# A change to a kernel

A Trainium2 kernel in raw Bass. Each change is traced through the code before it is run; then its result is given, and at the end why.

## The inputs

From the reference program:

~~~python
D_MODEL = 1024
BATCH = 1
SEQ = 512
DEPTH = 2
RW_HEADS = 8
RW_HEAD_DIM = 64
RW_W = RW_HEADS * RW_HEAD_DIM
DECAY_LORA = 64
ICLR_LORA = 64
GATE_LORA = 128
LNX_EPS = 64e-5
RW_COLS = 3 * RW_W + DECAY_LORA + ICLR_LORA + GATE_LORA
POOL_GROUPS = 4
POOL_W = 512
POOL_GW = POOL_W // POOL_GROUPS
POOL_WINDOWS = (2, 4, 8, 16)
POOL_MAXW = 16
CONV_W = 512
CONV_K = 3
ATT_HQ = 8
ATT_HKV = 2
ATT_G = ATT_HQ // ATT_HKV
ATT_HD = 64
ATT_WINDOW = 128
ATT_BLOCK = 128
ROPE_THETA = 10000.0
ATT_COLS = (ATT_HQ + 2 * ATT_HKV) * ATT_HD
N_BRANCH = 4
GATE_COLS = N_BRANCH * D_MODEL
IN_COLS = RW_COLS + POOL_W + 3 * CONV_W + ATT_COLS + GATE_COLS
IN_SPLITS = (RW_COLS, RW_COLS + POOL_W, RW_COLS + POOL_W + 3 * CONV_W, RW_COLS + POOL_W + 3 * CONV_W + ATT_COLS)
D_FF = ((8 * D_MODEL // 3 + 255) // 256) * 256
NORM_EPS = 1e-6
kernel_name = 'hybrid_gated_parallel_block'
~~~

The reference program's inputs, by name, type and shape:

~~~text
x: float32 [1, 512, 1024]
positions: int32 [1, 512]
norm1_g: float32 [2, 1024]
w_in: float32 [2, 1024, 8704]
shift_mu: float32 [2, 1792]
w_decay_up: float32 [2, 64, 512]
w0: float32 [2, 512]
a_up: float32 [2, 64, 512]
a0: float32 [2, 512]
g_up: float32 [2, 128, 512]
k_k: float32 [2, 512]
k_a: float32 [2, 512]
r_k: float32 [2, 8, 64]
lnx_g: float32 [2, 512]
lnx_b: float32 [2, 512]
w_rwkv_out: float32 [2, 512, 1024]
pool_w: float32 [2, 4, 128, 128]
pool_scale: float32 [2, 512]
w_pool_out: float32 [2, 512, 1024]
conv_w: float32 [2, 3, 512]
w_conv_out: float32 [2, 512, 1024]
q_norm_g: float32 [2, 64]
k_norm_g: float32 [2, 64]
sinks: float32 [2, 8]
w_attn_out: float32 [2, 512, 1024]
w_o: float32 [2, 1024, 1024]
norm2_g: float32 [2, 1024]
w_ffn_gate: float32 [2, 1024, 2816]
w_ffn_up: float32 [2, 1024, 2816]
w_ffn_down: float32 [2, 2816, 1024]
~~~

## The kernel

This version passes the check below. Parts that the changes do not touch are left out, as marked.

~~~python
from contextlib import ExitStack
import math
import concourse.bass as bass
from concourse import mybir
F32 = mybir.dt.float32
F32R = mybir.dt.float32r
I32 = mybir.dt.int32
U8 = mybir.dt.uint8
ACT = mybir.ActivationFunctionType
ALU = mybir.AluOpType
AX = mybir.AxisListType.X
LAYERS = 2
SEQ = 512
D_MODEL = 1024
KT = D_MODEL // 128
# ... lines 16 to 28 left out
FT = D_FF // 128
# ... lines 30 to 34 left out
CB = 4
# ... lines 36 to 44 left out
C_WO = C_SCAN + C_BRANCH
C_FFN = C_WO + KT * KT // CB
# ... lines 47 to 51 left out
ACCS = 4
# ... lines 53 to 59 left out
T_WO = T_OUT_A + KT
T_FFN = T_WO + KT
# ... lines 62 to 76 left out
CONST_COLS = _c
# ... lines 78 to 82 left out
MASK_COLS = _c
def hybrid_gated_parallel_block(nc, x_dram, pos_dram, w_dram, params_dram, consts_dram, masks_dram, out_dram):
# ... lines 85 to 88 left out
    with ExitStack() as ctx:
        at = [(nc.sbuf_base + 63) // 64 * 64]
        def place(name, shape, dt, offset=None):
            size = mybir.dt.size(dt)
            for n in shape[1:]:
                size *= n
            if offset is None:
                offset = at[0]
                at[0] += (size + 63) // 64 * 64
            assert offset + size <= nc.sbuf_usable_end, (name, offset + size)
            return nc.alloc_sbuf_tensor_at(name, list(shape), dt, offset=offset)
        xT = place("xT", [128, KT, SEQ], F32)
        yd_hi = place("yd_hi", [128, 4, SEQ], F32R, at[0] - KT * SEQ * 4)
        yd_lo = place("yd_lo", [128, 4, SEQ], F32R, at[0] - KT * SEQ * 2)
        consts = place("consts", [128, CONST_COLS], F32)
        masks = place("masks", [128, MASK_COLS], U8)
        params = place("params", [128, PARAM_COLS], F32)
        cosT = place("cosT", [128, SEQ], F32)
        sinT = place("sinT", [128, SEQ], F32)
        raw = place("raw", [128, RING, CB * 128], F32)
        w_hi = place("w_hi", [128, RING, CB * 128], F32R)
        w_lo = place("w_lo", [128, RING, CB * 128], F32R)
# ... lines 111 to 116 stand in the diff
        wcl = place("wcl", [128, 4, 2], F32)
        stat = place("stat", [128, 64], F32)
        one_minus_ka = place("one_minus_ka", [128, 4], F32)
        rstd = place("rstd", [128, SEQ], F32)
        U = at[0]
        KB = 1024
        workA = place("workA", [128, 32, 512], F32, U)
        y2_hi = place("y2_hi", [128, 2, 4, SEQ], F32R, U + 64 * KB)
        y2_lo = place("y2_lo", [128, 2, 4, SEQ], F32R, U + 80 * KB)
        yraw = place("yraw", [128, 4, SEQ], F32, U)
        workR = place("workR", [128, 44, 512], F32, U + 8 * KB)
        g_bonus = place("g_bonus", [128, 2, 4, SEQ], F32, U + 16 * KB)
# ... lines 129 to 139 left out
        aux = [ctx.enter_context(nc.psum_tensor(f"aux{i}", [128, 512], F32)) for i in range(4)]
        def con(name, w=None):
            c = CON[name]
            return consts[:, c:c + (w or 128)]
# ... lines 144 to 152 left out
        def W(i, n=512, off=0):
            return workA[:, :, :].rearrange("p s n -> p (s n)")[:, i * 512 + off:i * 512 + off + n]
        def R(i, n=512):
            return workR[:, :, :].rearrange("p s n -> p (s n)")[:, i * 512:i * 512 + n]
        def sems(names, prefix=""):
            made = {n: ctx.enter_context(nc.semaphore(prefix + n)) for n in names.split()}
# ... lines 159 to 168 stand in the diff
            "st_A st_R st_B st_K st_V st_G st_bonus "
            "cs_ready y_full y_hi_ready y_ready pool_raw pool_mm qraw_ready qsq_ready qssq_done qvar_ready "
# ... lines 171 to 173 left out
        S, scan_sems = sems(
# ... lines 175 to 179 left out
        class Step:
            def __init__(self, eng, sem):
                self.eng, self.sem, self.n = eng, sem, 0
            def __call__(self, ins, by=1):
                ins.then_inc(self.sem, by)
                self.n += by
                self.eng.wait_ge(self.sem, self.n)
        def last_chunk(tile):
            if tile < PROJ_TILES:
                return max(2 * tile + 2, 2 * ACCS)
            if T_MIX_A <= tile < T_OUT_A:
                return C_SCAN + 2 * (tile - T_MIX_A) + 2
            if T_OUT_A <= tile < T_WO:
                return C_SCAN + 2 * KT + (tile - T_OUT_A) + 1
            if tile < T_MIX_A:
                g, second = divmod(tile - T_MIX, 2)
                return C_PROJ + C_GROUP * g + 2 + second
            if tile < T_FFN:
                return C_WO + 2 * (tile - T_WO) + 2
# ... lines 199 to 217 stand in the diff
            dve.reciprocal(rstd[:, :], rstd[:, :]).then_inc(D["rstd"], 1)
            dve.wait_ge(D["rstd"], i + 1)
        def h_act(act, i, hf):
            for k in range(KT):
                act.wait_ge(L["h_full"], i * KT + k + 1)
                act.activation(h_hi[:, k, :], hf[k % 2], ACT.Copy).then_inc(L["h_hi_ready"], 1)
        def h_dve(dve, i, gain, hf):
            def low(k):
                dve.wait_ge(L["h_hi_ready"], i * KT + k + 1)
                dve.tensor_tensor(h_lo[:, k, :], hf[k % 2], h_hi[:, k, :].bitcast(F32), ALU.subtract)\
                    .then_inc(L["h_ready"], 1)
            for k in range(KT):
                if k >= 2:
                    dve.wait_ge(L["h_ready"], i * KT + k - 1)
                dve.scalar_tensor_tensor(hf[k % 2], xT[:, k, :], par(gain, k), rstd[:, :], ALU.mult, ALU.mult)\
                    .then_inc(L["h_full"], 1)
                if k >= 1:
                    low(k - 1)
            low(KT - 1)
        def first_tiles_pe(pe, chunk0, i):
            for k in range(KT):
                pe.wait_ge(L["split_ready"], chunk0 + k + 1)
                pe.wait_ge(L["h_ready"], i * KT + k + 1)
                hi, lo = h_rhs[k]
                for t in range(ACCS):
                    wh, wl = (w[:, k % RING, t * 128:t * 128 + 128] for w in (w_hi, w_lo))
# ... lines 244 to 249 stand in the diff
                c, b = divmod(first + k, CB)
                slot = (slot0 + c) % RING
# ... lines 252 to 256 left out
                pe.matmul(bank[:, :], wh, hi, start=(k == 0), stop=False)
                pe.matmul(bank[:, :], wh, lo, start=False, stop=False)
# ... lines 259 to 264 stand in the diff
            act.wait_ge(L["acc_free"], tile - 2)
            act.activation(sg, acc[bank0][:, :], ACT.Sigmoid).then_inc(L["gate_sig"], 1)
        def group_dve(dve, n, tile, bank0, done, sg, tmp, out, first):
            dve.wait_ge(L["chunk_done"], done)
# ... lines 269 to 272 left out
            if not first:
                dve.wait_ge(L["acc_free"], tile + 2)
                dve.tensor_tensor(out, out, tmp, ALU.add).then_inc(L["mixed_ready"], 1)
# ... lines 276 to 285 left out
        def split_chunks(pool, c0, c1, parts):
            def split(s, loaded, free, done):
                if loaded is not None:
                    pool.wait_ge(L[f"raw{s}"], loaded)
                if free is not None:
                    pool.wait_ge(L["chunk_done"], free)
                pool.tensor_tensor(w_hi[:, s, :], raw[:, s, :], con("ones", 1).broadcast_to([128, CB * 128]), ALU.mult).then_inc(L["split_hi"], 1)
                pool.wait_ge(L["split_hi"], done)
# ... lines 294 to 299 left out
                    split(s, r * 16 + 16 * (1 - parts), r * RING + (s - RING + 1), r * RING + (s + 1))
# ... lines 301 to 327 stand in the diff
                c3 = 2 * math.pi - c1 - c2
                big = 1.5 * 2.0 ** 23
                for i, shift in ((3, 0.0), (4, 0.25)):
                    step(dve.tensor_scalar(W(5), W(2), 1 / (2 * math.pi), shift, ALU.mult, ALU.add))
                    step(dve.tensor_scalar(W(5), W(5), big, None, ALU.add))
                    step(dve.tensor_scalar(W(5), W(5), -big, None, ALU.add))
                    step(dve.scalar_tensor_tensor(W(i), W(5), -c1, W(2), ALU.mult, ALU.add))
                    step(dve.scalar_tensor_tensor(W(i), W(5), -c2, W(i), ALU.mult, ALU.add))
                    step(dve.scalar_tensor_tensor(W(i), W(5), -c3, W(i), ALU.mult, ALU.add))
# ... lines 337 to 347 stand in the diff
                act.activation(cosT[:, :], W(4), ACT.Sin)
        GB = R(0, 2048).rearrange("p (g j w t) -> p g j w t", g=2, j=4, w=2)
        GK = R(4, 2048).rearrange("p (g j w t) -> p g j w t", g=2, j=4, w=2)
        per_head = lambda i: R(i, 1024).rearrange("p (g j t) -> p g j t", g=2, j=4)
        M, MT, MAin, nMA = (per_head(i) for i in (8, 10, 14, 16))
        X = [per_head(12), per_head(38)]
# ... lines 354 to 377 left out
        with nc.Fori(0, LAYERS) as layer:
            with nc.Block() as block:
                HF = [W(3), W(4)]
# ... lines 381 to 402 left out
                def _(sp):
                    sp.dma_start(x_keep, xT[:, :, :]).then_inc(L["x_kept"], 16)
# ... lines 405 to 409 left out
                    sp.wait_ge(L["chunk_done"], C_BRANCH_B)
# ... lines 411 to 419 left out
                def _(pool):
                    split_chunks(pool, 0, C_SCAN, 1)
                @block.tensor
                def _(pe):
                    def proj(tile):
                        pe.wait_ge(L["acc_free"], tile - ACCS + 1)
# ... lines 426 to 445 left out
                    def rk_sum(j):
                        pe.wait_ge(L["rk_ready"], j + 1)
                        pe.matmul(aux[0][:, :], con("same_head"), rk_, start=True, stop=True).then_inc(L["rk_done"], 1)
# ... lines 449 to 468 left out
                    def q_ssq(i):
                        pe.wait_ge(L["qsq_ready"], i + 1)
                        pe.matmul(aux[2][:, :], con("same_head"), qsq, start=True, stop=True).then_inc(L["qssq_done"], 1)
                    def q_rot(i):
# ... lines 473 to 475 left out
                        pe.matmul(aux[3][:, :], con("rot"), qraw[i % 3], start=True, stop=True).then_inc(L["rot_done"], 1)
# ... lines 477 to 488 left out
                    def gate(n):
                        tile = T_MIX + 2 * n
                        pe.wait_ge(L["acc_free"], tile - ACCS + 1)
                        blocks_pe(pe, acc[tile % ACCS], 0, h_rhs, C_PROJ + C_GROUP * n, C_GROUP * n % RING)
                    def output(n):
                        tile = T_MIX + 2 * n + 1
                        pe.wait_ge(L["acc_free"], tile - ACCS + 1)
# ... lines 496 to 505 left out
                    for b in range(TT):
                        mm = pe.transpose(aux[0][:, b * 128:b * 128 + 128], qraw[5 % 3][:, b * 128:b * 128 + 128],
                                          con("eye"))
                    mm.then_inc(L["v_turned"], 1)
# ... lines 510 to 514 left out
                    for n in range(8):
                        b, jj = divmod(n, 2)
                        for tj in range(2):
                            for pr in range(2):
                                rows = slice(64 * pr, 64 * pr + 64)
                                keys = kA if pr == jj else kB
                                mm = pe.matmul(aux[pr][:, tj * 256:tj * 256 + 256],
# ... lines 522 to 527 stand in the diff
                        pe.wait_ge(L["probs_ready"], n + 1)
                        if n >= 1:
                            pe.wait_ge(L["yd_ready"], n)
                        for pr in range(2):
                            for s in range(4):
                                mm = pe.transpose(aux[2 + pr][:, s * 128:s * 128 + 128],
                                                  probs[n % 2][:, pr * 512 + s * 128:pr * 512 + s * 128 + 128],
                                                  con("eye"))
# ... lines 536 to 541 stand in the diff
                        for pr in range(2):
                            for tj in range(2):
                                for blk in range(2):
                                    src = pr * 512 + tj * 256 + blk * 128
                                    mm = pe.matmul(aux[2][64 * pr:64 * pr + 64, tj * 128:tj * 128 + 128],
                                                   vtok[:, b + blk, 64 * jj:64 * jj + 64], pT[:, src:src + 128],
                                                   start=(blk == 0), stop=(blk == 1))
                        mm.then_inc(L["pv_done"], 1)
                @block.scalar
# ... lines 551 to 557 stand in the diff
                            act.wait_ge(L["vstep"], n + 2)
                        else:
                            act.wait_ge(L["acc_free"], shifted[n - 3] + 1)
                        act.activation(praw[n % 3][:, 1:513], acc[tile % ACCS][:, :], ACT.Copy)\
# ... lines 562 to 577 left out
                    for j in range(4):
# ... lines 579 to 602 left out
                        act.activation(Cs, acc[(t + 3) % ACCS][:, :], ACT.Copy).then_inc(L["cs_ready"], 1)
# ... lines 604 to 607 left out
                    def q_raw(i, tile):
# ... lines 609 to 611 left out
                        act.activation(qraw[i % 3], acc[tile % ACCS][:, :], ACT.Copy).then_inc(L["qraw_ready"], 1)
                    for i in range(4):
# ... lines 614 to 620 left out
                        act.activation(pbuf[:, 16:528], acc[(t + 1) % ACCS][:, :], ACT.Copy).then_inc(L["pool_raw"], 1)
# ... lines 622 to 626 left out
                    def gate(n):
                        t = T_MIX + 2 * n
                        group_act(act, n + 1, t, t % ACCS, last_chunk(t), sgA[n % 2])
# ... lines 630 to 636 left out
                    gate(1)
                    for n in range(8):
                        b, jj = divmod(n, 2)
                        act.wait_ge(L["negmax_ready"], n + 1)
                        for s in range(4):
                            act.activation(probs[n % 2][:, s * 256:s * 256 + 256], probs[n % 2][:, s * 256:s * 256 + 256],
# ... lines 643 to 655 stand in the diff
                            act.wait_ge(L["x_kept"], 16)
                        act.activation(yd_hi[:, 2 * jj:2 * jj + 2, b * 128:b * 128 + 128],
# ... lines 658 to 660 left out
                        act.wait_ge(L[f"st_{name}"], 64)
                @block.vector
# ... lines 663 to 677 stand in the diff
                        step(dve.tensor_tensor(d_, p[:, 0:512], p[:, 1:513], ALU.subtract))
                        free(dve.scalar_tensor_tensor(out, d_, par("mu", row_order[tile]), p[:, 1:513],
                                                      ALU.mult, ALU.add))
# ... lines 681 to 685 left out
                    def conv_in(j):
                        t = T_JOINT + 6 * j + 3
                        done(t + 1)
                        dve.wait_ge(L["cs_ready"], j + 1)
                        free(dve.tensor_tensor(cu[:, 2:514], Cs, acc[(t + 1) % ACCS][:, :], ALU.mult), 2)
                    def conv_out(j):
# ... lines 692 to 699 left out
                        dve.tensor_tensor(yf[j % 2], ct, acc[(t + 2) % ACCS][:, :], ALU.mult).then_inc(L["y_full"], 1)
# ... lines 701 to 781 left out
                    def q_turn(i):
# ... lines 783 to 786 left out
                        dve.tensor_tensor(out, qcos, qrst, ALU.add).then_inc(L["qk_ready"], 1)
# ... lines 788 to 807 left out
                    def mix_in(n):
                        t = T_MIX + 2 * n
                        group_dve(dve, n + 1, t, t % ACCS, last_chunk(t + 1), sgA[n % 2], tmpA, mixed[:, n % 8, :],
                                  n < 8)
                    sinks = params[:, COL["sinks"]:COL["sinks"] + 8].rearrange("p (j q) -> p q j", q=2)
                    mix_in(0)
                    for n in range(8):
# ... lines 815 to 817 left out
                        bias = con("bias" if b else "bias_first", 256).unsqueeze(1).broadcast_to([128, 2, 256])
                        for pr in range(2):
                            step(dve.scalar_tensor_tensor(
                                P[:, pr * 512:pr * 512 + 512].rearrange("p (t n) -> p t n", t=2),
                                aux[pr][:, :].rearrange("p (t n) -> p t n", t=2), 0.125, bias, ALU.mult, ALU.add))
                        step(dve.tensor_reduce(stat[:, 0:4], P.rearrange("p (h n) -> p h n", h=4), AX, ALU.max))
                        sk = sinks[:, :, 2 * jj:2 * jj + 2]
                        m4 = stat[:, 0:4].rearrange("p (q t) -> p q t", q=2)
                        step(dve.tensor_tensor(m4, m4, sk, ALU.max))
# ... lines 827 to 833 stand in the diff
                        p4 = P.rearrange("p (h n) -> p h n", h=4)
                        dve.tensor_tensor(p4, p4, stat[:, 8:12].unsqueeze(2).broadcast_to([128, 4, 256]), ALU.mult)\
                            .then_inc(L["probs_ready"], 1)
                        dve.wait_ge(L["turned"], n + 1)
# ... lines 838 to 845 stand in the diff
                                          aux[2][:, 0:256].rearrange("p (t n) -> p t n", t=2),
                                          yd_hi[:, 2 * jj:2 * jj + 2, tok].bitcast(F32), ALU.subtract)\
                            .then_inc(L["yd_ready"], 1)
            with nc.Fori(0, TT) as tt:
                with nc.Block() as block:
                    @block.sync
                    def _(sp):
# ... lines 853 to 871 left out
                    def _(pool):
# ... lines 873 to 877 left out
                            pool.tensor_tensor(w_hi[:, s, :], raw[:, s, :], con("ones", 1).broadcast_to([128, CB * 128]),
                                               ALU.mult).then_inc(S["step_hi"], 1)
# ... lines 880 to 899 left out
                    def _(pe):
                        filled = [0]
                        def fill(n):
                            for i in range(filled[0], filled[0] + n):
# ... lines 904 to 912 left out
                                mm = pe.matmul(bank[:, :], wl, hi, start=False, stop=(k in (KT - 1, KT + 3)))
                                if b == CB - 1:
                                    mm.then_inc(S["step_chunk"], 1)
                            filled[0] += n
                        for i, src in enumerate((AR[:, :, 0, :], Bf, Kf, Vf)):
                            for j in range(4):
                                mm = pe.transpose(bank4(aux[i])[:, j, :], src[:, j, :], con("eye"))
                            mm.then_inc(S["turned4"], 1)
                        free = ("tokA_ready", "tokB_ready", "tokK_ready", "tokV_ready")
                        def gram(src, sem, done):
                            for g in range(2):
                                for i in range(2):
                                    b = 2 * g + i
                                    done(b)
                                    for j in range(2 * i, 2 * i + 2):
                                        mm = pe.matmul(aux[b][:, (j % 2) * 256:(j % 2) * 256 + 256], src[rows(g), j, :],
                                                       AR[rows(g), j, :, :].rearrange("p w t -> p (w t)"),
                                                       start=True, stop=True)
                                    mm.then_inc(S[sem], 1)
# ... lines 932 to 935 left out
                        for g in range(2):
                            pe.wait_ge(S["base_ready"], g + 1)
                            pe.wait_ge(S["gramK_ready"], 2 * g + 1)
                            for j in range(4):
                                mm = pe.transpose(bank4(aux[2 * g])[:, j, :], MT[:, g, j, :], con("eye"))
                            mm.then_inc(S["base_turned"], 1)
                        pe.wait_ge(S["gramK_ready"], 4)
                        for g in range(2):
                            for j in range(4):
                                mm = pe.matmul(aux[1][:, (4 * g + j) * 64:(4 * g + j) * 64 + 64], GK[:, g, j, 0, :],
                                               Vtok[:, j, g, :], start=True, stop=True)
                        mm.then_inc(S["tkv_done"], 1)
                        fill(1)
                        last = len(LEVELS) - 1
                        for l in range(len(LEVELS)):
                            for g in range(2):
# ... lines 952 to 955 left out
                                for j in range(4):
                                    mm = pe.matmul(packed(aux[2 * g], l, 0)[:, j], GB[:, g, j, 0, :],
                                                   half1(M[:, g, j, :], l, 0), start=True, stop=True)
                                mm.then_inc(S["lx"], 1)
# ... lines 960 to 962 left out
                            for g in range(2):
                                pe.wait_ge(S["lx_ready"], 2 * l + g + 1)
                                for j in range(4):
# ... lines 966 to 968 left out
                                    mm = pe.matmul(packed(aux[2 * g + 1], l, 1)[:, j], X[l % 2][:, g, j, :],
                                                   half1(MT[:, g, j, :], l, 1), start=True, stop=True)
                                mm.then_inc(S["lm"], 1)
                        fill(1)
                        for g in range(2):
                            pe.wait_ge(S["lm_ready"], 4 * last + g + 1)
                            for j in range(4):
                                mm = pe.matmul(bank4(aux[2 * g])[:, j, :], MT[:, g, j, :], MAin[:, g, j, :],
                                               start=True, stop=True)
                            mm.then_inc(S["ma_done"], 1)
# ... lines 979 to 981 left out
                        for g in range(2):
                            for j in range(4):
                                mm = pe.matmul(bank4(aux[0])[rows(g), j, :], nMA[:, g, j, 0:64],
                                               Bblk[:, j, g].rearrange("p c n -> p (c n)"), start=True, stop=True)
                        mm.then_inc(S["pt_mm"], 1)
                        for g in range(2):
                            for j in range(4):
                                mm = pe.matmul(bank4(aux[1])[rows(g), j, :], nMA[:, g, j, 0:64], GB[:, g, j, 1, :],
                                               start=True, stop=True)
                        mm.then_inc(S["reff_mm"], 1)
                        fill(1)
                        pe.wait_ge(S["blk2_ready"], 4)
                        for g in range(2):
                            for j in range(4):
                                pe.matmul(bank4(aux[2])[rows(g), j, :], Ktok[:, j, g, :],
                                          Vblk[:, j, g].rearrange("p c n -> p (c n)"), start=True, stop=False)
                                mm = pe.matmul(bank4(aux[2])[rows(g), j, :], Btok[:, j, g, :],
                                               nMTblk[:, j, g].rearrange("p c n -> p (c n)"), start=False, stop=True)
                        mm.then_inc(S["q_mm"], 1)
                        def advance(c, bank):
                            for g in range(2):
                                for j in range(4):
                                    mm = pe.matmul(bank[rows(g), j * 64:j * 64 + 64], PT[rows(g), j, c, :],
                                                   state[rows(g), c, j, :], start=True, stop=True)
                            mm.then_inc(S["s_mm"], 1)
# ... lines 1007 to 1013 left out
                        for g in range(2):
                            for j in range(4):
# ... lines 1016 to 1018 left out
                                for c in range(2):
                                    mm = pe.matmul(bank4(aux[3])[rows(g), j, 64 * c:64 * c + 64], state[rows(g), c, j, :],
                                                   R_eff[rows(g), j, 64 * c:64 * c + 64], start=False, stop=(c == 1))
                        mm.then_inc(S["y_mm"], 1)
                        assert filled[0] == C_STEP * CB
                    @block.scalar
                    def _(act):
# ... lines 1026 to 1059 left out
                    def _(dve):
# ... lines 1061 to 1100 left out
                        def mix_in(i):
                            dve.wait_ge(S["step_sig"], i + 1)
                            dve.wait_ge(S["step_chunk"], 3 * i + 3)
                            step(dve.tensor_tensor(tmpS, sgS[i], acc[2 * i + 1][:, :], ALU.mult))
                            step(dve.tensor_tensor(mixed_out(i), mixed_out(i), tmpS, ALU.add))
# ... lines 1106 to 1127 left out
                        for c in range(2):
# ... lines 1129 to 1135 left out
                            dve.tensor_tensor(state[:, 1 - c], part, Qs[:, :, c, :], ALU.add).then_inc(S["s_ready"], 1)
                nc.all_engine_barrier(sems_to_clear=scan_sems)
            with nc.Block() as block:
                HF = [tmpN[:, 0, :], tmpN[:, 1, :]]
# ... lines 1140 to 1143 left out
                def _(sp):
# ... lines 1145 to 1150 left out
                    sp.dma_start(xT[:, :, :], x_keep).then_inc(L["x_back"], 16)
                    load_chunks(sp, first, C_SCAN + 2 * RING, C_FFN + 4 * RING)
                    sp.wait_ge(L["h_ready"], 2 * KT)
                    sp.dma_start(params[:, :], params_dram[bass.ds(layer + 1, 1)].rearrange("a p n -> (a p) n"))\
                        .then_inc(L["param_next"], 16)
# ... lines 1156 to 1159 left out
                    sp.wait_ge(L["param_next"], 16)
                @block.gpsimd
                def _(pool):
                    split_chunks(pool, C_SCAN, C_END, 2)
                @block.tensor
                def _(pe):
                    def gate(m):
                        if m >= ACCS:
                            pe.wait_ge(L["gate_sig"], GROUPS + m - ACCS + 1)
                        blocks_pe(pe, acc[m % ACCS], 0, h_rhs, C_SCAN + 2 * m, 2 * m)
# ... lines 1170 to 1177 left out
                    for m in range(1, KT):
                        gate(m)
                    for m in range(KT):
                        if m < ACCS:
                            pe.wait_ge(L["gate_sig"], GROUPS + ACCS + m + 1)
                        else:
                            pe.wait_ge(L["acc_free"], T_MIX_A + 2 * (m - ACCS + 1))
                        blocks_pe(pe, acc[m % ACCS], 0, [(ya_hi[:, k, :], ya_lo[:, k, :]) for k in range(4)],
                                  C_OUT_A + m, m, L["ya_ready"] if m == 0 else None)
                    for m in range(KT):
# ... lines 1188 to 1196 stand in the diff
                        for i in range(4):
                            pe.wait_ge(L["acc_free"], it * 4 + (T_FFN + i - ACCS + 1))
                            blocks_pe(pe, acc[i], 0, h_rhs, it * 8 + (C_FFN + 2 * i), 2 * i)
                    for m in range(KT):
# ... lines 1201 to 1209 stand in the diff
                        act.wait_ge(L["chunk_done"], last_chunk(T_MIX_A + m))
                        act.activation(gate_a[:, m, :], acc[m % ACCS][:, :], ACT.Sigmoid).then_inc(L["gate_sig"], 1)
# ... lines 1212 to 1214 left out
                    gate(0)
# ... lines 1216 to 1218 left out
                    for m in range(1, KT):
                        gate(m)
# ... lines 1221 to 1224 left out
                    for m in range(KT):
                        act.wait_ge(L["mixed_ready"], KT + m + 1)
# ... lines 1227 to 1250 stand in the diff
                    step = Step(dve, L["astep"])
                    for j in range(4):
                        y = yraw[:, j, :]
                        dve.wait_ge(L["ymean_mm"], j + 1)
                        dve.scalar_tensor_tensor(y, aux[j][:, :], -1.0 / 64, y, ALU.mult, ALU.add)\
# ... lines 1256 to 1258 left out
                    for j in range(4):
                        dve.wait_ge(L["yvar_mm"], j + 1)
                        dve.tensor_scalar(tmpY[:, j, :], aux[j][:, :], 1.0 / 64, LNX_EPS, ALU.mult, ALU.add)\
# ... lines 1262 to 1278 left out
                    for m in range(KT):
                        dve.wait_ge(L["chunk_done"], last_chunk(T_OUT_A + m))
                        dve.wait_ge(L["gate_sig"], GROUPS + m + 1)
                        dve.tensor_tensor(gate_a[:, m, :], gate_a[:, m, :], acc[m % ACCS][:, :], ALU.mult)\
                            .then_inc(L["acc_free"], 2)
                        dve.wait_ge(L["acc_free"], T_MIX_A + 2 * m + 2)
                        dve.tensor_tensor(mixed[:, m, :], mixed[:, m, :], gate_a[:, m, :], ALU.add)\
                            .then_inc(L["mixed_ready"], 1)
                        if m >= 1:
                            low(m - 1)
# ... lines 1289 to 1294 stand in the diff
                    root_dve(dve, L, 0)
                    dve.wait_ge(L["acc_free"], T_FFN)
                    h_dve(dve, 1, "norm2", HF)
                    def hidden(it, done):
                        for i in range(2):
# ... lines 1300 to 1306 stand in the diff
                            f = bass.ds(it * 2 + i, 1)
                            dve.tensor_tensor(hid_lo[:, f, :].rearrange("p a n -> p (a n)"), tF[i],
# ... lines 1309 to 1318 stand in the diff
                    root_dve(dve, L, 1)
            nc.all_engine_barrier(sems_to_clear=layer_sems)
        with nc.Block() as block:
            @block.sync
            def _(sp):
                sp.dma_start(out_dram, xT[:, :, :]).then_inc(setup["out_stored"], 16)
                sp.wait_ge(setup["out_stored"], 16)
def tile_blocks(w, rows, cols):
    L = w.shape[0]
    return w.reshape(L, rows, 128, cols, 128).transpose(0, 3, 1, 2, 4)
def weight_stream(inp):
# ... lines 1330 to 1343 left out
    gate, up = (tile_blocks(inp[n], KT, FT) for n in ("w_ffn_gate", "w_ffn_up"))
# ... lines 1345 to 1349 left out
    L, n = s.shape[:2]
# ... lines 1351 to 1355 left out
    L = inp["x"].shape[0] and inp["w_in"].shape[0]
# ... lines 1357 to 1414 left out
~~~

## The check

Each version is built for the chip and then run in the instruction-level simulator with its race detector on. The run must end, and the outputs must be finite and agree with the reference within bounds. A version can fail by a data race, a semaphore race, a deadlock, NaN or inf, wrong values, a read of memory that it has not written, or a refusal by the build. The simulator fills memory that was never written with NaN and refuses most reads of bytes that still belong to an earlier tile. The race detector takes semaphore waits and drains, with what follows from them, as order. Queue order serves between TensorE's matmuls and transposes, except in the row-tile case below; on another engine it does not order a compute instruction's write after an earlier compute instruction's read, whatever the distance. It also counts as data races, when nothing orders them, two engines on one PSUM bank and 32-partition quadrant, reads included; two matmuls from different row tiles of one tiling mode into one bank and quadrant; and two Pool instructions in which different Q7 cores both read or both write the same 16 partitions, the cores being counted from each operand's start partition. A wait on an engine's compute instruction covers its earlier compute instructions. Most reads of SBUF or PSUM bytes last written under another tensor's name are refused, padding included.

## Change 1, to the kernel above

~~~diff
--- before.py
+++ after.py
@@ -111,6 +111,7 @@
         h_hi = place("h_hi", [128, KT, SEQ], F32R)
         h_lo = place("h_lo", [128, KT, SEQ], F32R)
         sq2 = place("sq2", [128, 2, SEQ], F32, at[0] - 2 * SEQ * 4)
+        sq_sum = place("sq_sum", [128, SEQ], F32, at[0] - 3 * SEQ * 4)
         mixed = place("mixed", [128, KT, SEQ], F32)
         state = place("state", [128, 2, 4, 64], F32)
         wc = place("wc", [128, 4, 8], F32)
@@ -159,10 +160,10 @@
             nums = [s.num for s in made.values()]
             assert max(nums) - min(nums) == len(nums) - 1
             return made, range(min(nums), max(nums) + 1)
-        setup, _ = sems("const_loaded x_loaded pos_loaded out_stored setup_step angle_ready sq ssq var root rstd params_first raw_first", "setup_")
+        setup, _ = sems("const_loaded masks_loaded x_loaded0 x_loaded1 x_loaded2 x_loaded3 pos_loaded out_stored setup_step angle_ready sq ssq var root rstd params_first raw_first", "setup_")
         L, layer_sems = sems(
             "x_kept x_back raw0 raw1 raw2 raw3 raw_ahead split_hi split_ready chunk_done acc_free "
-            "h_full h_hi_ready h_ready sq ssq var root rstd param_next "
+            "h_full h_hi_ready h_ready sq sq_added ssq var root rstd first_done param_next "
             "first_operands gbonus_loaded ymean_mm yc_ready ysq_ready yvar_mm yvar_ready yroot_ready yfin_ready ya_hi_ready ya_ready "
             "vstep pad_ready astep praw_ready lora_in_ready lora_done sig_done g_done L_ready Lprev_ready E_done "
             "kksq_ready kkssq_done kk_clamped kk_root rk_ready rk_done staged "
@@ -199,19 +200,27 @@
             if tile < T_DOWN:
                 return C_FFN + max(2 * (tile - T_FFN) + 2, 2 * ACCS)
             return C_DOWN + -(-(tile - T_DOWN + 1) * FT // CB)
-        def square_act(act, D, i, k):
-            if i + k >= 2:
-                act.wait_ge(D["ssq"], i * KT + k - 1)
-            act.activation(sq2[:, k % 2, :], xT[:, k, :], ACT.Square).then_inc(D["sq"], 1)
-        def square_pe(pe, D, i, k):
-            pe.wait_ge(D["sq"], i * KT + k + 1)
-            pe.matmul(aux[0][:, :], con("ones"), sq2[:, k % 2, :], start=(k == 0), stop=(k == KT - 1))\
-                .then_inc(D["ssq"], 1)
+        def square_act(act, i, k):
+            if k >= 2:
+                act.wait_ge(L["sq_added"], i * (KT - 2) + max(k - 2, 1))
+            act.activation(sq2[:, k % 2, :], xT[:, k, :], ACT.Square).then_inc(L["sq"], 1)
+        def add_square_dve(dve, i, k):
+            dve.wait_ge(L["sq"], i * KT + k + 1)
+            if k >= 2:
+                dve.wait_ge(L["sq_added"], i * (KT - 2) + k - 1)
+            dve.tensor_tensor(sq_sum[:, :], sq2[:, 0, :] if k == 1 else sq_sum[:, :], sq2[:, k % 2, :], ALU.add)\
+                .then_inc(L["sq_added"], 1)
+        def square_pe(pe, i):
+            pe.wait_ge(L["sq_added"], (i + 1) * (KT - 2))
+            pe.matmul(aux[0][:, :], con("ones"), sq_sum[:, :], start=True, stop=False)
+            pe.wait_ge(L["sq"], (i + 1) * KT)
+            pe.matmul(aux[0][:, :], con("ones"), sq2[:, (KT - 1) % 2, :], start=False, stop=True)\
+                .then_inc(L["ssq"], 1)
         def root_act(act, D, i):
             act.wait_ge(D["var"], i + 1)
             act.activation(rstd[:, :], rstd[:, :], ACT.Sqrt).then_inc(D["root"], 1)
         def root_dve(dve, D, i):
-            dve.wait_ge(D["ssq"], (i + 1) * KT)
+            dve.wait_ge(D["ssq"], i + 1)
             dve.tensor_scalar(rstd[:, :], aux[0][:, :], 1.0 / D_MODEL, NORM_EPS, ALU.mult, ALU.add)\
                 .then_inc(D["var"], 1)
             dve.wait_ge(D["root"], i + 1)
@@ -244,6 +253,8 @@
                     pe.matmul(acc[t][:, :], wh, hi, start=(k == 0), stop=False)
                     pe.matmul(acc[t][:, :], wh, lo, start=False, stop=False)
                     mm = pe.matmul(acc[t][:, :], wl, hi, start=False, stop=(k == KT - 1))
+                    if k == KT - 1 and t < ACCS - 1:
+                        mm.then_inc(L["first_done"], 1)
                 mm.then_inc(L["chunk_done"], 1)
         def blocks_pe(pe, bank, first, rhs, chunk0, slot0=0, ready=None):
             for k, (hi, lo) in enumerate(rhs):
@@ -259,6 +270,13 @@
                 mm = pe.matmul(bank[:, :], wl, hi, start=False, stop=(k == len(rhs) - 1))
                 if b == CB - 1:
                     mm.then_inc(L["chunk_done"], 1)
+        def tile_done(eng, tile):
+            if tile < ACCS - 1:
+                eng.wait_ge(L["first_done"], tile + 1)
+            elif T_FFN <= tile < T_FFN + ACCS - 1:
+                eng.wait_ge(L["first_done"], ACCS - 1 + tile - T_FFN + 1)
+            else:
+                eng.wait_ge(L["chunk_done"], last_chunk(tile))
         h_rhs = [(h_hi[:, k, :], h_lo[:, k, :]) for k in range(KT)]
         def group_act(act, n, tile, bank0, done, sg):
             act.wait_ge(L["chunk_done"], done)
@@ -301,27 +319,29 @@
         with nc.Block() as block:
             @block.sync
             def _(sp):
-                sp.dma_start(consts[:, :], consts_dram).then_inc(setup["const_loaded"], 16)
-                sp.dma_start(W(6, MASK_COLS), masks_dram).then_inc(setup["const_loaded"], 16)
-                sp.dma_start(xT[:, :, :], x_dram).then_inc(setup["x_loaded"], 16)
                 sp.dma_start(W(0).bitcast(I32), pos_dram.rearrange("a s -> (a s)").partition_broadcast(128))\
                     .then_inc(setup["pos_loaded"], 16)
+                sp.dma_start(consts[:, :], consts_dram).then_inc(setup["const_loaded"], 16)
+                for k in range(0, KT, 2):
+                    sp.dma_start(xT[:, k:k + 2, :], x_dram[:, k:k + 2, :]).then_inc(setup[f"x_loaded{k // 2}"], 16)
+                sp.dma_start(W(6, MASK_COLS), masks_dram).then_inc(setup["masks_loaded"], 16)
                 sp.dma_start(params[:, :], params_dram[0]).then_inc(setup["params_first"], 16)
                 sp.dma_start(raw[:, :, :], stream[0:RING].rearrange("c p n -> p c n")).then_inc(setup["raw_first"], 16)
                 sp.wait_ge(setup["params_first"], 16)
                 sp.wait_ge(setup["raw_first"], 16)
             @block.tensor
             def _(pe):
-                pe.wait_ge(setup["const_loaded"], 32)
+                pe.wait_ge(setup["const_loaded"], 16)
                 for k in range(KT):
-                    square_pe(pe, setup, 0, k)
+                    pe.wait_ge(setup["sq"], k + 1)
+                    mm = pe.matmul(aux[0][:, :], con("ones"), W(24 + k), start=(k == 0), stop=(k == KT - 1))
+                mm.then_inc(setup["ssq"], 1)
             @block.vector
             def _(dve):
                 step = Step(dve, setup["setup_step"])
-                dve.wait_ge(setup["const_loaded"], 32)
-                step(dve.tensor_copy(masks[:, :], W(6, MASK_COLS)))
                 dve.wait_ge(setup["pos_loaded"], 16)
                 step(dve.tensor_copy(W(1), W(0).bitcast(I32)))
+                dve.wait_ge(setup["const_loaded"], 16)
                 step(dve.tensor_scalar(W(2), W(1), consts[:, CON["inv_freq"]:CON["inv_freq"] + 1], None, ALU.mult))
                 c1 = 6.28125
                 c2 = float(int((2 * math.pi - c1) * 2 ** 21)) / 2 ** 21
@@ -337,11 +357,13 @@
                     step(dve.tensor_scalar(W(i), W(i), shift * 2 * math.pi, math.pi, ALU.add, ALU.min))
                     dve.tensor_scalar(W(i), W(i), -math.pi, None, ALU.max).then_inc(setup["angle_ready"], 1)
                 root_dve(dve, setup, 0)
+                dve.wait_ge(setup["masks_loaded"], 16)
+                dve.tensor_copy(masks[:, :], W(6, MASK_COLS))
             @block.scalar
             def _(act):
-                act.wait_ge(setup["x_loaded"], 16)
                 for k in range(KT):
-                    square_act(act, setup, 0, k)
+                    act.wait_ge(setup[f"x_loaded{k // 2}"], 16)
+                    act.activation(W(24 + k), xT[:, k, :], ACT.Square).then_inc(setup["sq"], 1)
                 root_act(act, setup, 0)
                 act.wait_ge(setup["angle_ready"], 2)
                 act.activation(sinT[:, :], W(3), ACT.Sin)
@@ -522,6 +544,8 @@
                                                Qf[2 * jj + tj][rows, b * 128:b * 128 + 128],
                                                keys[rows, b * 128:b * 128 + 256], start=True, stop=True)
                         mm.then_inc(L["scores_done"], 1)
+                        if n == 7:
+                            gate(15)
                         output(2 * n + 1)
                         if n < 7:
                             gate(2 * n + 2)
@@ -536,6 +560,7 @@
                         mm.then_inc(L["turned"], 1)
                         if n < 7:
                             output(2 * n + 2)
+                        if n < 6:
                             gate(2 * n + 3)
                         pe.wait_ge(L["pt_a"], n + 1)
                         pe.wait_ge(L["pt_v"], n + 1)
@@ -551,7 +576,7 @@
                 def _(act):
                     h_act(act, 0, HF)
                     def done(tile):
-                        act.wait_ge(L["chunk_done"], last_chunk(tile))
+                        tile_done(act, tile)
                     def shift_in(tile, n):
                         done(tile)
                         if n < 3:
@@ -643,13 +668,12 @@
                                            ACT.Exp, bias=stat[:, 4 + s:5 + s], accum_out=stat[:, 8 + s:9 + s])\
                                 .then_inc(L["exp_done"], 1)
                         act.activation(stat[:, 12:16], stat[:, 12:16], ACT.Exp).then_inc(L["exp_done"], 1)
-                        if n < 7:
-                            gate(2 * n + 2)
+                        gate(2 * n + 2 if n < 7 else 15)
                         act.wait_ge(L["turned"], n + 1)
                         if n >= 1:
                             act.wait_ge(L["pv_done"], n)
                         act.activation(pT[:, 0:512], aux[2][:, :], ACT.Copy).then_inc(L["pt_a"], 1)
-                        if n < 7:
+                        if n < 6:
                             gate(2 * n + 3)
                         act.wait_ge(L["pv_done"], n + 1)
                         if n == 0:
@@ -663,15 +687,15 @@
                 def _(dve):
                     step = Step(dve, L["vstep"])
                     free = Step(dve, L["acc_free"])
+                    h_dve(dve, 0, "norm1", HF)
                     step(dve.memset(state[:, 0], 0.0))
                     for p in praw:
                         step(dve.memset(p[:, 0:1], 0.0))
                     step(dve.memset(cu[:, 0:2], 0.0))
                     step(dve.tensor_scalar(one_minus_ka[:, :], params[:, COL["k_a"]:COL["k_a"] + 4], -1.0, 1.0,
                                            ALU.mult, ALU.add))
-                    h_dve(dve, 0, "norm1", HF)
                     def done(tile):
-                        dve.wait_ge(L["chunk_done"], last_chunk(tile))
+                        tile_done(dve, tile)
                     def mix(tile, n, out):
                         dve.wait_ge(L["praw_ready"], n + 1)
                         p = praw[n % 3]
@@ -827,7 +851,8 @@
                         step(dve.tensor_tensor(stat[:, 12:16].rearrange("p (q t) -> p q t", q=2), sk, m4, ALU.subtract))
                         dve.tensor_scalar(stat[:, 4:8], stat[:, 0:4], -1.0, None, ALU.mult)\
                             .then_inc(L["negmax_ready"], 1)
-                        mix_in(2 * n + 1)
+                        if n < 7:
+                            mix_in(2 * n + 1)
                         dve.wait_ge(L["exp_done"], 5 * n + 5)
                         step(dve.tensor_tensor(stat[:, 8:12], stat[:, 8:12], stat[:, 12:16], ALU.add))
                         step(dve.reciprocal(stat[:, 8:12], stat[:, 8:12]))
@@ -838,8 +863,7 @@
                         if n >= 1:
                             dve.wait_ge(L["pv_done"], n)
                         dve.tensor_copy(pT[:, 512:1024], aux[3][:, :]).then_inc(L["pt_v"], 1)
-                        if n < 7:
-                            mix_in(2 * n + 2)
+                        mix_in(2 * n + 2 if n < 7 else 15)
                         dve.wait_ge(L["yd_hi_ready"], n + 1)
                         tok = slice(b * 128, b * 128 + 128)
                         dve.tensor_tensor(yd_lo[:, 2 * jj:2 * jj + 2, tok],
@@ -1188,9 +1212,7 @@
                         pe.wait_ge(L["acc_free"], T_WO + (m - ACCS + 1) * (2 if m < ACCS else 1))
                         blocks_pe(pe, acc[m % ACCS], 0, [(mx_hi[:, k, :], mx_lo[:, k, :]) for k in range(KT)],
                                   C_WO + 2 * m, 2 * m, L["mx_ready"] if m == 0 else None)
-                        if m >= 1:
-                            square_pe(pe, L, 0, m - 1)
-                    square_pe(pe, L, 0, KT - 1)
+                    square_pe(pe, 0)
                     pe.wait_ge(L["acc_free"], T_FFN)
                     first_tiles_pe(pe, C_FFN, 1)
                     with pe.Fori(1, FT // 2) as it:
@@ -1201,9 +1223,7 @@
                         pe.wait_ge(L["acc_free"], T_DOWN + m - ACCS + 1)
                         blocks_pe(pe, acc[m % ACCS], m * FT, [(hid_hi[:, k, :], hid_lo[:, k, :]) for k in range(FT)],
                                   C_DOWN, 0, L["hid_ready"] if m == 0 else None)
-                        if m >= 1:
-                            square_pe(pe, L, 1, m - 1)
-                    square_pe(pe, L, 1, KT - 1)
+                    square_pe(pe, 1)
                 @block.scalar
                 def _(act):
                     def gate(m):
@@ -1227,24 +1247,24 @@
                         act.activation(mx_hi[:, m, :], mixed[:, m, :], ACT.Copy).then_inc(L["mx_hi_ready"], 1)
                     for m in range(KT):
                         act.wait_ge(L["acc_free"], T_WO + m + 1)
-                        square_act(act, L, 0, m)
+                        square_act(act, 0, m)
                     root_act(act, L, 0)
                     h_act(act, 1, HF)
                     def hidden(it, done):
                         for i in range(2):
-                            act.wait_ge(L["chunk_done"], done(i))
+                            done(i)
                             act.wait_ge(L["acc_free"], it * 4 + (T_FFN + 2 * i))
                             act.activation(sgF[i], acc[2 * i][:, :], ACT.Sigmoid).then_inc(L["sig_ffn"], 1)
                         for i in range(2):
                             act.wait_ge(L["acc_free"], it * 4 + (T_FFN + 2 * i + 2))
                             act.activation(hid_hi[:, bass.ds(it * 2 + i, 1), :].rearrange("p a n -> p (a n)"), tF[i],
                                            ACT.Copy).then_inc(L["hid_hi_ready"], 1)
-                    hidden(0, lambda i: last_chunk(T_FFN))
+                    hidden(0, lambda i: tile_done(act, T_FFN + 2 * i))
                     with act.Fori(1, FT // 2) as it:
-                        hidden(it, lambda i: it * 8 + (C_FFN + 4 * i + 2))
+                        hidden(it, lambda i: act.wait_ge(L["chunk_done"], it * 8 + (C_FFN + 4 * i + 2)))
                     for m in range(KT):
                         act.wait_ge(L["acc_free"], T_DOWN + m + 1)
-                        square_act(act, L, 1, m)
+                        square_act(act, 1, m)
                     root_act(act, L, 1)
                 @block.vector
                 def _(dve):
@@ -1289,6 +1309,8 @@
                     low(KT - 1)
                     dve.wait_ge(L["x_back"], 16)
                     for m in range(KT):
+                        if m >= 2:
+                            add_square_dve(dve, 0, m - 1)
                         dve.wait_ge(L["chunk_done"], last_chunk(T_WO + m))
                         dve.tensor_tensor(xT[:, m, :], xT[:, m, :], acc[m % ACCS][:, :], ALU.add)\
                             .then_inc(L["acc_free"], 1)
@@ -1300,7 +1322,7 @@
                             dve.wait_ge(L["sig_ffn"], it * 2 + (i + 1))
                             dve.tensor_tensor(tF[i], sgF[i], acc[2 * i][:, :], ALU.mult).then_inc(L["acc_free"], 1)
                             dve.wait_ge(L["acc_free"], it * 4 + (T_FFN + 2 * i + 1))
-                            dve.wait_ge(L["chunk_done"], done(i))
+                            done(i)
                             dve.tensor_tensor(tF[i], tF[i], acc[2 * i + 1][:, :], ALU.mult).then_inc(L["acc_free"], 1)
                         for i in range(2):
                             dve.wait_ge(L["hid_hi_ready"], it * 2 + (i + 1))
@@ -1309,10 +1331,12 @@
                                               hid_hi[:, f, :].rearrange("p a n -> p (a n)").bitcast(F32), ALU.subtract)\
                                 .then_inc(L["hid_ready"], 1)
                         dve.wait_ge(L["hid_ready"], it * 2 + 2)
-                    hidden(0, lambda i: last_chunk(T_FFN))
+                    hidden(0, lambda i: tile_done(dve, T_FFN + 2 * i + 1))
                     with dve.Fori(1, FT // 2) as it:
-                        hidden(it, lambda i: it * 8 + (C_FFN + 4 * i + 4))
+                        hidden(it, lambda i: dve.wait_ge(L["chunk_done"], it * 8 + (C_FFN + 4 * i + 4)))
                     for m in range(KT):
+                        if m >= 2:
+                            add_square_dve(dve, 1, m - 1)
                         dve.wait_ge(L["chunk_done"], last_chunk(T_DOWN + m))
                         dve.tensor_tensor(xT[:, m, :], xT[:, m, :], acc[m % ACCS][:, :], ALU.add)\
                             .then_inc(L["acc_free"], 1)
~~~

### Trace

1. The hunks in order.
   - `sq_sum`, 2048 bytes at `at[0] - 3*SEQ*4`, next to `sq2`.
   - New semaphores: `masks_loaded`, `x_loaded0..3`, `sq_added`, `first_done`.
   - Square helpers: DVE adds squares 0..6, PE does two matmuls into `aux[0]`, `ssq` counts 1 per norm.
   - `first_tiles_pe` increments `first_done`; `tile_done` waits on it.
   - Setup: DMA order, squares in `W(24+k)`, mask copy moved last.
   - Attention loop: gate 15 moves from n=6 to n=7 on PE and ACT; `mix_in(15)` moves later on DVE.
   - `h_dve` goes before the memsets.
   - Final block: per-tile `square_pe` calls removed, `add_square_dve` inserted, `hidden` takes waiting lambdas.

2. Placement. `h_lo` is the last placement before `sq2`, so `sq2` is `h_lo[:,6:8]` and `sq_sum` is `h_lo[:,5]`. Space does not grow. Could PE still read `h_lo[:,5]` when the first add writes it? The first add (k=1) runs at m=2, after DVE waited `last_chunk(T_WO + 1)` at m=1. That wait covers every earlier matmul, the `h_rhs` gates included. WO itself reads `mx_hi`/`mx_lo`, whose placement is left out; nothing printed puts them on that slot.

3. Sum of squares, i=0.
   - Adds run for m=2..7, so k=1..6: six increments, matching KT-2.
   - k=1 computes `sq2[0]+sq2[1]` after `sq>=2`. k=2 waits `sq>=3` and `sq_added>=1`. k=6 waits `sq>=7` and `sq_added>=5`. The read of `sq_sum` always follows its previous completed write.
   - `square_act` k=2 and k=3 overwrite slots 0 and 1 read by add 1, and both wait `sq_added>=1`. k=4 overwrites square 2 and waits 2. k=7 overwrites square 5 and waits 5. Each count matches the reader.
   - PE waits `sq_added>=6`, multiplies `sq_sum`, waits `sq>=8`, then multiplies `sq2[1]`, which holds square 7. All eight squares count once.

4. Same, i=1: waits are 6+max(k-2,1), `sq>=8+k+1`, then PE at 12 and 16. Square 0 needs `acc_free` T_DOWN+1, long after the norm that rewrote `h_lo`. Only DVE increments `sq_added`, so no wait can be met by another engine.

5. Can these waits form a cycle? DVE at m waits for square m-1. That square needs `acc_free` T_WO+m (given at m-1) and at most add m-3. Square 7 needs add 5, done at m=6. No cycle.

6. When is `h_lo` rewritten? `root_dve` waits `ssq >= i+1`. The increment sits on the second matmul, PE completes in order, and both adds and squares precede it through the PE waits. So the reads of `sq_sum` and `sq2` precede the `h_dve` writes. `xT` updates in the down phase follow the same chain. `aux[0]` is rewritten for i=1 only after DVE adds that follow its `root_dve` read.

7. `first_done`. At k=7, tiles t=0,1,2 each increment once, and t=3 carries `chunk_done`; no matmul gets both. Block one gives 1,2,3 and the FFN call gives 4,5,6. `tile_done` waits tile+1, or 3+(tile-T_FFN)+1. ACT uses T_FFN -> 4 and T_FFN+2 -> 6. DVE uses T_FFN+1 -> 5, then T_FFN+3 -> `chunk_done` C_FFN+8.
   Do early readers touch a bank under write? The bank of tile t is finished at that increment; PE writes the other `acc` banks. For `HF` reuse, PE had waited `h_ready` 8 before k=7, so both readers of `HF` are done. `first_done` lies in `layer_sems` and is cleared at the layer barrier.

8. `h_dve` before the memsets. The final `low(7)` reads `HF` without a DVE wait afterwards. Could a memset hit `HF`? `HF` is `W(3)`, `W(4)`, fully overwritten by `h_dve`. In the passing order the zeros were written first and had to survive that, so `state[:,0]`, `praw` column 0 and `cu[:,0:2]` lie outside it. The vstep numbers are unchanged: state 1, `praw` 2,3,4, and `shift_in` waits n+2. `h_dve` needs only ACT's `h_act`, which comes first on ACT, so nothing stalls.

9. Setup. `const_loaded` now has one DMA and waits of 16. ACT waits each `x_loaded` before its two slices. The first squares go to `workA` slots 24..31, U+48 to U+64 KiB, written by ACT and read by PE under `sq>=k+1`. PE adds one `ssq`, and `root_dve` waits 1. Does the mask DMA at `W(6)` reach slot 24? That takes MASK_COLS above 9216; the constant is computed in left-out lines and nothing printed suggests such a size.
   The mask copy waits `masks_loaded` and has no increment. The block's end orders it, as it must for the `sinT`/`cosT` activations, whose `W(3)`/`W(4)` inputs `h_dve` overwrites. `x_dram[:, k:k+2, :]` fits `xT`'s shape.

10. Attention, end of loop. PE order was ... gate14, output14, gate15, output15 and still is, so chunks and ring slots do not change.
    - n=6: DVE `mix_in(13)` needs output 13, issued after scores 6, and gate 13's sigmoid from ACT n=5. ACT gate 14 needs `acc_free` T_MIX+26, given by mix 12. DVE `mix_in(14)` uses output 14, issued before PV.
    - n=7: PE gate 15 needs T_MIX+27 and output 15 needs T_MIX+28; mix 13 has given 28. ACT runs the exps first, then gate 15, which waits T_MIX+28. DVE gets `exp_done` 40 without needing gate 15, issues `probs_ready` 8, PE turns, DVE copies `pT`, then `mix_in(15)`. No cycle.
    - `sgA[1]` is rewritten by gate 15 after mix 13 freed it. A middle trip, n=3: gates 8 and 9, mixes 7 and 8, as before.

11. Is a wait lost with the moved `mix_in(15)`? At n=7 the `stat` work that follows waits `exp_done`, and the pT copy keeps `turned` and `pv_done`. `yd_lo` still waits `yd_hi_ready`. Scores n rewrite `aux[0..1]` after `probs_ready` n, which follows DVE's reads.

12. Weighing. Semaphores grow by six; the full total cannot be formed from the printed lines. The riskiest new access is `sq_sum` over live `h_lo` bytes: its first write is closed by `dve.wait_ge(L["chunk_done"], last_chunk(T_WO + m))` at m=1, its end by `dve.wait_ge(D["ssq"], i + 1)`. No fault was found; the forecast is a pass, with residual doubt on the left-out placements.

Verdict before the run: it passes the check (chance of passing: 88 in 100).

### Result

The version passed the check.

## Why change 1 passed

A near version failed with a semaphore race:

~~~text
SemaphoreRace: Activation (I-168) waits for semaphore $102 setup_x_loaded >= 16, which can be met by SP (I-92) (incremented it to 16) and also by SP (I-95) (incremented it to 64): on hardware the wait may pass after either.
~~~

From that version to this one:

~~~diff
--- before.py
+++ after.py
@@ -161,5 +161,5 @@
             assert max(nums) - min(nums) == len(nums) - 1
             return made, range(min(nums), max(nums) + 1)
-        setup, _ = sems("const_loaded masks_loaded x_loaded pos_loaded out_stored setup_step angle_ready sq ssq var root rstd params_first raw_first", "setup_")
+        setup, _ = sems("const_loaded masks_loaded x_loaded0 x_loaded1 x_loaded2 x_loaded3 pos_loaded out_stored setup_step angle_ready sq ssq var root rstd params_first raw_first", "setup_")
         L, layer_sems = sems(
             "x_kept x_back raw0 raw1 raw2 raw3 raw_ahead split_hi split_ready chunk_done acc_free "
@@ -324,5 +324,5 @@
                 sp.dma_start(consts[:, :], consts_dram).then_inc(setup["const_loaded"], 16)
                 for k in range(0, KT, 2):
-                    sp.dma_start(xT[:, k:k + 2, :], x_dram[:, k:k + 2, :]).then_inc(setup["x_loaded"], 16)
+                    sp.dma_start(xT[:, k:k + 2, :], x_dram[:, k:k + 2, :]).then_inc(setup[f"x_loaded{k // 2}"], 16)
                 sp.dma_start(W(6, MASK_COLS), masks_dram).then_inc(setup["masks_loaded"], 16)
                 sp.dma_start(params[:, :], params_dram[0]).then_inc(setup["params_first"], 16)
@@ -363,5 +363,5 @@
             def _(act):
                 for k in range(KT):
-                    act.wait_ge(setup["x_loaded"], 16 * (k // 2 + 1))
+                    act.wait_ge(setup[f"x_loaded{k // 2}"], 16)
                     act.activation(W(24 + k), xT[:, k, :], ACT.Square).then_inc(setup["sq"], 1)
                 root_act(act, setup, 0)
~~~

The easiest place to break is the split load of `xT`. SP starts four DMAs in a row without waiting between them, and ACT squares each pair of slices as soon as that pair lands.

In the near version all four incremented one `x_loaded`, and ACT waited `16 * (k // 2 + 1)`. The message says that the wait for 16 could be met by SP I-92 and also by I-95, which took the count to 64. The DMA page of the Trainium skill gives the rule: a DMA's 16 is a sum of increments from engines that finish independently. When two DMAs in flight share a semaphore, the later one's early increments can fill the earlier one's count. A wait for 16 would then not prove that slices 0 and 1 had landed.

Here `then_inc(setup[f"x_loaded{k // 2}"], 16)` pairs with `act.wait_ge(setup[f"x_loaded{k // 2}"], 16)`. Each semaphore has one DMA, so 16 means that pair alone is complete. `masks_loaded` is likewise separate from `const_loaded`.

Another new access, `sq_sum` over `h_lo[:, 5]`, first happens after DVE's `last_chunk(T_WO + 1)` wait. The six adds match the PE wait `(i + 1) * (KT - 2)`, and `h_dve` rewrites `h_lo` only after `ssq`. The simulator pass does not establish behaviour on a chip.

The trace in hindsight. Steps 2 to 6 close the `sq_sum` risk and step 7 the `first_done` counts. Step 9 says "ACT waits each `x_loaded` before its two slices", which is true, but omits why four separate semaphores are needed; the near run shows that this decides the case.

Step 5 is false in "at most add m-3": at m=3, square 2 waits `sq_added` >= 1, which is add 1, or m-2. DVE issues that add at m=2, so there is still no cycle.

Steps 2, 8 and 9 rested partly on left-out placements and on MASK_COLS; the pass settles these for the simulated run.

To carry over. When one DMA load is split into several in flight, check that each partial wait has a semaphore incremented by only the DMA it stands for, or that every other increment of it is ordered after the wait or after the increments that the wait counts; without such order, rising thresholds on a shared semaphore do not identify which piece landed.
